# A change to a kernel

A Trainium2 kernel in Tile. Each change is traced through the code before it is run; then its result is given, and at the end why.

## The inputs

From the reference program:

~~~python
D_MODEL = 2048
BATCH = 1
SEQ = 256
DEPTH = 1
DEC_BATCH = 1
DEC_SEQ = 32
PAST_LEN = 128
CHUNK = 64
N_HEADS = 16
QK_NOPE = 128
QK_ROPE = 64
V_HEAD = 128
Q_LORA = 512
KV_LORA = 512
POOL_WINDOWS = (2, 4, 8, 16)
POOL_GROUPS = len(POOL_WINDOWS)
POOL_WIDTH = D_MODEL // 2
POOL_GC = POOL_WIDTH // POOL_GROUPS
POOL_HIST = max(POOL_WINDOWS) - 1
D_FF = 5632
N_BRANCH = 2
D_IN = POOL_WIDTH + Q_LORA + KV_LORA + QK_ROPE + N_BRANCH * D_MODEL
ROPE_THETA = 10000.0
EPS = 1e-6
Q_BLOCK = 128
SM_SCALE = (QK_NOPE + QK_ROPE) ** -0.5
NEG_INF = -1e30
kernel_name = 'hybrid_pool_mla_macaron_stream_step'
_first_inputs = setup_inputs
_narrow_inputs = setup_inputs
~~~

The reference program's inputs, by name, type and shape:

~~~text
x_prompt: float32 [1, 256, 2048]
x_sample: float32 [1, 32, 2048]
cache_ckv: float32 [1, 1, 128, 512]
cache_krope: float32 [1, 1, 128, 64]
state_pool: float32 [1, 1, 15, 1024]
g_ffn1: float32 [1, 2048]
w1_gate: float32 [1, 2048, 5632]
w1_up: float32 [1, 2048, 5632]
w1_down: float32 [1, 5632, 2048]
g_mix: float32 [1, 2048]
w_in: float32 [1, 2048, 6208]
g_q_lat: float32 [1, 512]
g_kv_lat: float32 [1, 512]
w_uq: float32 [1, 512, 16, 192]
w_uk: float32 [1, 512, 16, 128]
w_uv: float32 [1, 512, 16, 128]
w_o_attn: float32 [1, 2048, 2048]
w_pool: float32 [1, 4, 256, 256]
pool_scale: float32 [1, 1024]
w_pool_out: float32 [1, 1024, 2048]
w_out: float32 [1, 2048, 2048]
g_ffn2: float32 [1, 2048]
w2_gate: float32 [1, 2048, 5632]
w2_up: float32 [1, 2048, 5632]
w2_down: float32 [1, 5632, 2048]
g_final: float32 [2048]
~~~

## The kernel

This version passes the check below.

~~~python
from contextlib import ExitStack
import concourse.bass as bass
import concourse.tile as tile
from concourse import mybir
from concourse.masks import make_identity
from concourse._compat import with_exitstack
F32 = mybir.dt.float32
F32R = mybir.dt.float32r
AF = mybir.ActivationFunctionType
ALU = mybir.AluOpType
AX = mybir.AxisListType
P = 128
D = 2048
KD = D // P
SEQ = 256
DEC = 32
T = SEQ + DEC
PAST = 128
S = T + PAST
FF = 5632
KF = FF // P
HEADS = 16
NOPE = 128
ROPE = 64
LAT = 512
KL = LAT // P
WINDOWS = (2, 4, 8, 16)
HIST = 15
EPS = 1e-6
SCALE = (NOPE + ROPE) ** -0.5
CHUNKS = ((0, 11), (11, 22), (22, 33), (33, 44))
TB = T // 3
T_BUFS = 78
RAW_BUFS = 5
SPLIT_BUFS = 4
LOAD_AHEAD = 5
SPLIT_AHEAD = 2
PIECE = 512
WARM = 9
@with_exitstack
def kernel_body(ctx: ExitStack, tc: tile.TileContext, i, o):
    nc = tc.nc
    pe, dve, act, pool, sp = nc.tensor, nc.vector, nc.scalar, nc.gpsimd, nc.sync
    cst = ctx.enter_context(tc.tile_pool(name="cst", bufs=1))
    tp = ctx.enter_context(tc.tile_pool(name="tp", bufs=T_BUFS))
    wraw = ctx.enter_context(tc.tile_pool(name="wraw", bufs=RAW_BUFS))
    wsp = ctx.enter_context(tc.tile_pool(name="wsp", bufs=SPLIT_BUFS))
    sm = ctx.enter_context(tc.tile_pool(name="sm", bufs=4))
    b2 = ctx.enter_context(tc.tile_pool(name="b2", bufs=2))
    b3 = ctx.enter_context(tc.tile_pool(name="b3", bufs=3))
    b4 = ctx.enter_context(tc.tile_pool(name="b4", bufs=4))
    psa = ctx.enter_context(tc.tile_pool(name="psa", bufs=8, space=bass.MemoryType.PSUM))
    hspill = tc.dram_tile([KD, P, T], F32, name="hspill")
    def col(name, dt=F32):
        return tp.tile([P, T], dt, tag="t", name=name)
    def acc():
        return psa.tile([P, 512], F32, tag="acc", name="acc")
    def f(ap):
        return ap.bitcast(F32)
    steps = []
    due = []
    now = [0]
    queued = []
    piece = [None]
    packed = set()
    def step(fn, src=None, n=0, load=None, split=None):
        if src is not None and load is None and queued:
            load = queued.pop(0)
        steps.append((src, n, fn, load, split, piece[0]))
    def later(lag, fn):
        due.append((now[0] + lag, fn))
    def run():
        weighted = [k for k, s in enumerate(steps) if s[0] is not None]
        raws, splits = {}, {}
        at = [0, 0, 0]
        def load_to(n):
            while at[0] < min(n, len(weighted)):
                k = weighted[at[0]]
                src, m, _, extra, _, _ = steps[k]
                if extra is not None:
                    extra()
                raw = wraw.tile([P, 1024], F32, tag="raw", name="raw")
                (act if at[0] < 2 else sp).dma_start(out=raw[:, :m], in_=src)
                raws[k] = raw
                at[0] += 1
        def split_some(n, count):
            while at[1] < min(n, len(weighted)) and count:
                k = weighted[at[1]]
                m, extra = steps[k][1], steps[k][4]
                if k not in splits:
                    if extra is not None:
                        extra()
                    splits[k] = (wsp.tile([P, 1024], F32R, tag="whi", name="whi"),
                                 wsp.tile([P, 1024], F32R, tag="wlo", name="wlo"))
                    at[2] = 0
                c = slice(at[2], m if steps[k][5] is None else min(m, at[2] + steps[k][5]))
                if k in packed:
                    hi, raw = (w[:, c].rearrange("p (j c) -> p j c", c=P) for w in (splits[k][0], raws[k]))
                    split_into(hi[:, :, :64], hi[:, :, 64:], raw[:, :, :64])
                else:
                    split_into(splits[k][0][:, c], splits[k][1][:, c], raws[k][:, c])
                at[2] = c.stop
                count -= 1
                if c.stop == m:
                    raws.pop(k)
                    at[1] += 1
        done = 0
        load_to(LOAD_AHEAD)
        start()
        for k, (src, n, fn, _, _, late) in enumerate(steps):
            now[0] = k
            load_to(done + 1 + LOAD_AHEAD)
            split_some(done + 1, 99)
            if late is None:
                split_some(done + 1 + SPLIT_AHEAD, 99)
            if src is not None:
                fn(*splits.pop(k))
                done += 1
            else:
                fn()
            ready = [d for d in due if d[0] <= k]
            due[:] = [d for d in due if d[0] > k]
            for _, g in ready:
                g()
            if late is not None:
                split_some(done + SPLIT_AHEAD, 1 if src is None else 2)
        while due:
            ready = list(due)
            due.clear()
            for _, g in ready:
                g()
    def mac(out, hi, lo, wcol, xh, xl, first, last):
        c = slice(wcol, wcol + P)
        pe.matmul(out, hi[:, c], xh, start=first, stop=False)
        pe.matmul(out, hi[:, c], xl, start=False, stop=False)
        pe.matmul(out, lo[:, c], xh, start=False, stop=last)
    def linear(blocks, xs, post, lag=1, n=T):
        st = {}
        nk = sum(b[2] for b in blocks)
        def body(k0, kn, hi, lo):
            if "ps" not in st:
                st["ps"] = acc()
                st["n"] = 0
            xh, xl = xs()
            for j in range(kn):
                mac(st["ps"][:, :n], hi, lo, j * P, xh[k0 + j], xl[k0 + j], st["n"] == 0, st["n"] == nk - 1)
                st["n"] += 1
            if st["n"] == nk:
                later(lag, lambda: post(st["ps"]))
        for src, k0, kn in blocks:
            step(lambda hi, lo, k0=k0, kn=kn: body(k0, kn, hi, lo), src, kn * P)
    def halves(w, m):
        return [(w[m, 0], 0, 8), (w[m, 1], 8, 8)]
    def split_act(src, scale_col, name):
        hi, lo = col(name + "h", F32R), col(name + "l", F32R)
        act.activation(hi, src, AF.Copy, scale=scale_col)
        dve.scalar_tensor_tensor(out=lo, in0=src, scalar=scale_col, in1=f(hi), op0=ALU.mult, op1=ALU.subtract)
        return hi, lo
    def split_into(hi, lo, src):
        act.copy(hi, src)
        dve.tensor_tensor(out=lo, in0=src, in1=f(hi), op=ALU.subtract)
    def split_dve(src, name):
        hi, lo = col(name + "h", F32R), col(name + "l", F32R)
        dve.tensor_copy(hi, src)
        dve.tensor_tensor(out=lo, in0=src, in1=f(hi), op=ALU.subtract)
        return hi, lo
    def square_into(st, src, apart=False):
        sq = col("sq")
        act.activation(sq, src, AF.Square)
        if "ss" not in st:
            st["ss"] = [sq]
        elif apart:
            st["ss"].append(sq)
        else:
            dve.tensor_tensor(out=st["ss"][0], in0=st["ss"][0], in1=sq, op=ALU.add)
    def keep_warm(n):
        ps = acc()
        for _ in range(n):
            pe.matmul(ps[:, :P], ones, ones, start=True, stop=True)
    def norm_part(st, x, first, last, cols):
        if first:
            st["sum"] = acc()
        for j in range(3):
            pe.matmul(st["sum"][:TB, j : j + 1], x[:, cols[j]], ones[:, 0:1],
                      start=first and j == 0, stop=last and j == 2)
    def norm_sum(st, width, cols):
        for n in range(st.get("done", 0), len(st["ss"])):
            norm_part(st, st["ss"][n], n == 0, n == len(st["ss"]) - 1, cols)
        ps = st["sum"]
        v = sm.tile([TB, 3], F32, tag="v", name="v")
        dve.tensor_scalar(v, ps[:TB, 0:3], 1.0 / width, EPS, op0=ALU.mult, op1=ALU.add)
        r = sm.tile([TB, 3], F32, tag="r3", name="r3")
        pool.tensor_tensor(out=r, in0=v, in1=mhalf, op=ALU.pow)
        st["r3"] = r
    blocks3 = [slice(j * TB, (j + 1) * TB) for j in range(3)]
    every3 = [slice(j, T, 3) for j in range(3)]
    def norm_spread(st):
        ps = acc()
        for j, c in enumerate(blocks3):
            pe.matmul(ps[:, c], st["r3"][:, j : j + 1].to_broadcast([TB, P]), ident[:TB, :TB], start=True, stop=True)
        st["r"] = ps[:, :T]
    def norm(st, width, name, scale=1.0):
        norm_sum(st, width, every3)
        r = st["r3"]
        if scale != 1.0:
            pool.tensor_scalar_mul(out=r, in0=r, scalar1=scale)
        through = tc.dram_tile([TB, 3], F32, name=name)
        sp.dma_start(out=through, in_=r)
        st["r"] = col("r")
        sp.dma_start(out=st["r"], in_=through.rearrange("p j -> (p j)").unsqueeze(0).to_broadcast([P, T]))
    def rope_rows(hd):
        return slice(64 * (hd % 2), 64 * (hd % 2) + 64)
    ident = cst.tile([P, P], F32, name="ident")
    ones = cst.tile([P, P], F32, name="ones")
    mhalf = cst.tile([TB, 3], F32, name="mhalf")
    prompt_p = [[cst.tile([P, (b + 1) * P], F32, name=f"p{q}{b}") for b in range(2)] for q in range(2)]
    gains = {n: cst.tile([P, w], F32, name=n) for n, w in
             (("g1", KD), ("gm", KD), ("g2", KD), ("gf", KD), ("gq", KL), ("gkv", KL), ("psc", 8))}
    cosT = cst.tile([P, T], F32, name="cosT")
    sinT = cst.tile([P, T], F32, name="sinT")
    inv16 = cst.tile([P, 4, 16], F32, name="inv16")
    hist = cst.tile([P, 8, HIST], F32, name="hist")
    krz = [cst.tile([P, S], F32, name=f"krz{j}") for j in range(2)]
    krh = cst.tile([P, SEQ], F32R, name="krh")
    krl = [cst.tile([P, SEQ], F32R, name=f"krl{j}") for j in range(2)]
    ckvh = cst.tile([P, KL, S], F32R, name="ckvh")
    ckvl = cst.tile([P, KL, S], F32R, name="ckvl")
    ckvn = cst.tile([P, KL, P], F32R, name="ckvn")
    pfar = cst.tile([P, P], F32, name="pfar")
    pnew = cst.tile([P, P], F32, name="pnew")
    osam = cst.tile([P, P], F32, name="osam")
    h = {}
    x1, x2, x3 = ({}, {}), ({}, {}), ({}, {})
    n1, n2, n3, n4, nkv, nq = {}, {}, {}, {}, {}, {}
    def enter(k, src, gain, xs, st):
        xs[0][k], xs[1][k] = split_act(src, gain[:, k : k + 1], "x")
        square_into(st, src)
    def ffn(wg, wu, wd, xs, st, last, name, together=None):
        extra = [lambda: norm(st, D, name)]
        ahead = False
        for c, (f0, f1) in enumerate(CHUNKS):
            mid = ({}, {})
            sv = {}
            def post_g(ps, m, sv=sv):
                z = col("z")
                dve.tensor_tensor(out=z, in0=ps[:, :T], in1=st["r"], op=ALU.mult)
                sv[m] = col("s")
                act.activation(sv[m], z, AF.Silu)
            def post_u(ps, m, sv=sv, mid=mid):
                u = col("u")
                dve.tensor_tensor(out=u, in0=ps[:, :T], in1=st["r"], op=ALU.mult)
                g = col("g")
                dve.tensor_tensor(out=g, in0=u, in1=sv.pop(m), op=ALU.mult)
                mid[0][m], mid[1][m] = split_dve(g, "m")
            if together is not None and c == 0:
                f0 += 2
                together(post_g, post_u)
            for m in range(f0, f1):
                for w, post in ((wg, post_g), (wu, post_u)):
                    linear(halves(w, m), lambda: xs, lambda ps, m=m, post=post: post(ps, m),
                           lag=5 if extra else 3 if ahead else 1)
                    ahead = bool(extra)
                    if extra:
                        step(extra.pop())
            f0 = CHUNKS[c][0]
            for m in range(KD):
                blocks = []
                k = f0
                while k < f1:
                    n = min(6, f1 - k)
                    blocks.append((wd[m, :, k * P : (k + n) * P], k, n))
                    k += n
                def post_d(ps, m=m, fin=(c == len(CHUNKS) - 1)):
                    dve.scalar_tensor_tensor(out=h[m], in0=ps[:, :T], scalar=0.5, in1=h[m], op0=ALU.mult, op1=ALU.add)
                    if fin:
                        last(m)
                linear(blocks, lambda mid=mid: mid, post_d)
    def start():
        dve.memset(ones, 1.0)
        act.copy(pfar, ones)
        keep_warm(WARM)
        make_identity(nc, ident)
        dve.memset(mhalf, -0.5)
        for p in prompt_p:
            for b in range(2):
                dve.memset(p[b][0:64, b * P + 64 :], 0.0)
        for j in range(2):
            other = slice(64 - 64 * j, 128 - 64 * j)
            pool.memset(krz[j][other], 0.0)
            pool.memset(f(krl[j][other]), 0.0)
        pool.memset(pnew[64:], 0.0)
    def load_gains():
        for n in ("gm", "g2", "gf", "gq", "gkv", "psc"):
            sp.dma_start(out=gains[n], in_=i[n])
    def first_tiles(post_g, post_u):
        ps = []
        def load_x(k):
            if k == 0:
                sp.dma_start(out=gains["g1"], in_=i["g1"])
            h[k] = col("h")
            sp.dma_start(out=h[k], in_=i["x"][:, k, :])
        def split_x(k):
            g = gains["g1"][:, k : k + 1]
            if k:
                x1[0][k], x1[1][k] = split_act(h[k], g, "x")
                return
            hi, lo = x1[0][k], x1[1][k] = col("xh", F32R), col("xl", F32R)
            dve.tensor_scalar_mul(out=hi, in0=h[k], scalar1=g)
            dve.scalar_tensor_tensor(out=lo, in0=h[k], scalar=g, in1=f(hi), op0=ALU.mult, op1=ALU.subtract)
        def body(k, hi, lo):
            if k == 0:
                ps.extend(acc() for _ in range(4))
            c = [slice(j * P, j * P + P) for j in range(4)]
            xh, xl = x1[0][k], x1[1][k]
            if k < 2:
                for j in range(4):
                    pe.matmul(ps[j][:, :T], hi[:, c[j]], xh, start=k == 0, stop=False)
                    pe.matmul(ps[j][:, :T], hi[:, c[j]], xl, start=False, stop=False)
                for j in range(4):
                    pe.matmul(ps[j][:, :T], lo[:, c[j]], xh, start=False, stop=False)
            else:
                for j in range(4):
                    mac(ps[j][:, :T], hi, lo, j * P, xh, xl, False, k == KD - 1)
            square_into(n1, h[k])
            if k == KD - 1:
                for j, post in enumerate((post_g, post_g, post_u, post_u)):
                    later(7, lambda j=j, post=post: post(ps[j], j % 2))
        for k in range(KD):
            step(lambda hi, lo, k=k: body(k, hi, lo), i["ws"][k], 512, lambda k=k: load_x(k), lambda k=k: split_x(k))
        queued.append(load_gains)
        for t, n in ((cosT, "cos"), (sinT, "sin"), (inv16, "inv16"), (hist, "hist")):
            queued.append(lambda t=t, n=n: sp.dma_start(out=t, in_=i[n]))
        queued.append(lambda: [sp.dma_start(out=krz[j][rope_rows(j), T:], in_=i["krpast"][rope_rows(j)]) for j in range(2)])
    def to_mix(m):
        enter(m, h[m], gains["gm"], x2, n2)
        pool.dma_start(out=hspill[m], in_=h[m])
        del h[m]
    ffn(i["wg1"], i["wu1"], i["wd1"], x1, n1, to_mix, "r1", together=first_tiles)
    pooled = ({}, {})
    def past_latents():
        act.activation(ckvn[:, :, 2 * DEC :], ones[:, : 2 * DEC].unsqueeze(1).to_broadcast([P, KL, 2 * DEC]), AF.Copy, scale=0.0)
        for k in range(KL):
            c = b4.tile([P, PAST], F32, tag="kn", name="past")
            sp.dma_start(out=c, in_=i["ckvpast"][:, k, :])
            act.copy(ckvh[:, k, T:], c)
            dve.tensor_tensor(out=ckvl[:, k, T:], in0=c, in1=f(ckvh[:, k, T:]), op=ALU.subtract)
    def post_z(ps, j):
        g, w = j // 2, WINDOWS[j // 2]
        z = b4.tile([P, SEQ + DEC + 2 * HIST], F32, tag="kn", name="z")
        pool.memset(z[:, 0:HIST], 0.0)
        pool.tensor_copy(z[:, HIST + SEQ : 2 * HIST + SEQ], hist[:, j, :])
        parts = ((HIST, 0, SEQ), (2 * HIST + SEQ, SEQ, DEC))
        for a, t0, n in parts:
            dve.tensor_tensor(out=z[:, a : a + n], in0=ps[:, t0 : t0 + n], in1=n2["r"][:, t0 : t0 + n], op=ALU.mult)
        width = SEQ + DEC + 2 * HIST
        cur, k = z, 1
        while k < w:
            nxt = b3.tile([P, width], F32, tag="vs", name="win")
            lo = 2 * k - 1
            pool.tensor_tensor(out=nxt[:, lo:], in0=cur[:, lo:], in1=cur[:, lo - k : width - k], op=ALU.add)
            cur, k = nxt, 2 * k
        pool.dma_start(out=o["pool"][:, j, 0, :], in_=z[:, SEQ : SEQ + HIST])
        pool.dma_start(out=o["pool"][:, j, 1, :], in_=z[:, width - HIST :])
        def finish():
            pd = col("pd")
            dve.tensor_tensor(out=pd[:, 0:16], in0=cur[:, HIST : HIST + 16], in1=inv16[:, g, :], op=ALU.mult)
            dve.tensor_tensor(out=pd[:, 0:16], in0=pd[:, 0:16], in1=z[:, HIST : HIST + 16], op=ALU.subtract)
            for a, t0, n in ((HIST + 16, 16, SEQ - 16), parts[1]):
                dve.scalar_tensor_tensor(out=pd[:, t0 : t0 + n], in0=cur[:, a : a + n], scalar=1.0 / w,
                                         in1=z[:, a : a + n], op0=ALU.mult, op1=ALU.subtract)
            pooled[0][j], pooled[1][j] = split_dve(pd, "pl")
        later(3, finish)
    x2s = lambda: x2
    for j in range(8):
        linear(halves(i["wz"], j), x2s, lambda ps, j=j: post_z(ps, j), lag=5 if j == 0 else 3 if j == 1 else 1)
        if j == 0:
            step(lambda: norm(n2, D, "r2"))
    vkv, vq, ckvf = {}, {}, {}
    qlat = ({}, {})
    def post_kv(ps, k):
        vkv[k] = col("vkv")
        dve.tensor_tensor(out=vkv[k], in0=ps[:, :T], in1=n2["r"], op=ALU.mult)
        square_into(nkv, vkv[k])
    def post_q(ps, k):
        v = col("vq")
        dve.tensor_tensor(out=v, in0=ps[:, :T], in1=n2["r"], op=ALU.mult)
        square_into(nq, v)
        qlat[0][k], qlat[1][k] = split_act(v, gains["gq"][:, k : k + 1], "ql")
    def rope_swap(ps):
        sw = col("sw")
        for q in range(4):
            a, b = 32 * q, 32 * (q ^ 1)
            act.copy(sw[a : a + 32], ps[b : b + 32, :T])
        return sw
    def rope(ps, cs, out):
        rope_sum(ps, rope_swap(ps), cs, out)
    def rope_sum(ps, sw, cs, out):
        dve.tensor_tensor(out=out, in0=ps[:, :T], in1=cs[0], op=ALU.mult)
        dve.tensor_tensor(out=sw, in0=sw, in1=cs[1], op=ALU.mult)
        dve.tensor_tensor(out=out, in0=out, in1=sw, op=ALU.add)
    def angles(r):
        cs = (col("cr"), col("sr"))
        pool.tensor_tensor(out=cs[0], in0=cosT, in1=r, op=ALU.mult)
        pool.tensor_tensor(out=cs[1], in0=sinT, in1=r, op=ALU.mult)
        return cs
    def half_linear(blocks, xs, post):
        ps = []
        def body(k0, kn, hi):
            if not ps:
                ps.append(acc())
            xh, xl = xs()
            for j in range(kn):
                for n, x in enumerate((xh, xl)):
                    pe.matmul(ps[0][:, :T], hi[:, j * P : j * P + P], x[k0 + j], start=k0 + j + n == 0,
                              stop=k0 + j == KD - 1 and n == 1)
            if k0 + kn == KD:
                later(1, lambda: post(ps[0]))
        for src, k0, kn in blocks:
            packed.add(len(steps))
            step(lambda hi, lo, k0=k0, kn=kn: body(k0, kn, hi), src, kn * P)
    def post_kr(ps):
        k, v, s = col("krn"), col("krv"), col("krs")
        for a, b in ((0, 64), (64, 0)):
            act.copy(s[a : a + 64], ps[b : b + 64, :T])
        dve.tensor_tensor(out=v, in0=ps[:, :T], in1=s, op=ALU.add)
        cs = angles(n2["r"])
        def turn():
            sw = rope_swap(v)
            def keep():
                rope_sum(v, sw, cs, k)
                pool.dma_start(out=o["krope"], in_=k[0:64])
                def parts():
                    act.copy(krh, k[:, :SEQ])
                    for j in range(2):
                        rows = rope_rows(j)
                        act.copy(krz[j][rows, :T], k[rows])
                    def lows():
                        for j in range(2):
                            rows = rope_rows(j)
                            dve.tensor_tensor(out=krl[j][rows], in0=k[rows, :SEQ], in1=f(krh[rows]), op=ALU.subtract)
                    later(1, lows)
                later(1, parts)
            later(1, keep)
        later(1, turn)
    def make_ckv(k):
        c = col("ckvf")
        dve.scalar_tensor_tensor(out=c, in0=vkv[k], scalar=gains["gkv"][:, k : k + 1], in1=nkv["r"],
                                 op0=ALU.mult, op1=ALU.mult)
        split_into(ckvh[:, k, :T], ckvl[:, k, :T], c)
        pool.dma_start(out=o["ckv"][:, k, :], in_=c)
        act.copy(ckvn[:, k, 0:DEC], f(ckvh[:, k, SEQ:T]))
        act.copy(ckvn[:, k, DEC : 2 * DEC], f(ckvl[:, k, SEQ:T]))
    half_linear(halves(i["wkr"], 0), x2s, post_kr)
    for k in range(KL):
        linear(halves(i["wkv"], k), x2s, lambda ps, k=k: post_kv(ps, k))
    step(past_latents)
    for k in range(KL):
        linear(halves(i["wq"], k), x2s, lambda ps, k=k: post_q(ps, k))
        if k == 1:
            step(lambda: norm(nkv, LAT, "rkv"))
        if k == 2:
            step(lambda: [later(3 * k + 2, lambda k=k: make_ckv(k)) for k in range(KL)])
    mixed = ({}, {})
    def pool_mix(gg, hi, lo):
        prev = None
        for g2 in range(2):
            for mt in range(2):
                ps = acc()
                j = 4 * gg + 2 * g2 + mt
                for kt in range(2):
                    kk = 4 * gg + 2 * g2 + kt
                    mac(ps[:, :T], hi, lo, ((g2 * 2 + mt) * 2 + kt) * P, pooled[0][kk], pooled[1][kk], kt == 0, kt == 1)
                if prev:
                    mix_out(*prev)
                prev = (ps, j)
        later(1, lambda: mix_out(*prev))
    def mix_out(ps, j):
        mixed[0][j], mixed[1][j] = split_act(ps[:, :T], gains["psc"][:, j : j + 1], "mx")
    ga, sb, gate = {}, {}, {}
    qcs = []
    def post_gate(ps, to, m):
        z = col("zg")
        dve.tensor_tensor(out=z, in0=ps[:, :T], in1=n2["r"], op=ALU.mult)
        to[m] = col("sg")
        act.activation(to[m], z, AF.Sigmoid)
    def post_a(ps, m):
        ga[m] = col("ga")
        dve.tensor_tensor(out=ga[m], in0=ps[:, :T], in1=gate.pop(m), op=ALU.mult)
    for m in range(KD):
        linear(halves(i["wga"], m), x2s, lambda ps, m=m: post_gate(ps, gate, m))
        if m < 2:
            step(lambda hi, lo, m=m: pool_mix(m, hi, lo), i["wpool"][m], 1024)
            continue
        if m == 2:
            step(lambda: norm(nq, LAT, "rq", SCALE))
        for k in range(3) if m == 2 else (m,):
            linear([(i["wpo"][k], 0, 8)], lambda: mixed, lambda ps, k=k: post_a(ps, k))
            if m == 2 and k == 2:
                step(lambda: qcs.append(angles(nq["r"])))
    for m in range(KD):
        linear(halves(i["wgb"], m), x2s, lambda ps, m=m: post_gate(ps, sb, m))
    qn, qr, kn, vt, vs = {}, {}, {}, {}, {}
    qns, qrs, kns, pr, pts = {}, {}, {}, {}, {}
    oh = ({}, {})
    def q_rope(pair, hi, lo):
        ps = acc()
        for kt in range(KL):
            mac(ps[:, :T], hi, lo, kt * P, qlat[0][kt], qlat[1][kt], kt == 0, kt == KL - 1)
        def post():
            qr[pair] = col("qr")
            rope(ps, qcs[0], qr[pair])
            def split():
                qrs[pair] = b2.tile([P, 2, P], F32R, tag="qrs", name="qrs")
                for j, (a, b) in enumerate(((0, 64), (64, 0))):
                    split_into(qrs[pair][a : a + 64, j, :], qrs[pair][b : b + 64, j, :], qr[pair][a : a + 64, P:SEQ])
            later(1, split)
        later(1, post)
    def q_nope(pair, j, hi, lo):
        ps = acc()
        for kt in range(KL):
            mac(ps[:, :T], hi, lo, (j * KL + kt) * P, qlat[0][kt], qlat[1][kt], kt == 0, kt == KL - 1)
        def post():
            hd = 2 * pair + j
            qn[hd] = col("qn")
            dve.tensor_tensor(out=qn[hd], in0=ps[:, :T], in1=nq["r"], op=ALU.mult)
            def split():
                qns[hd] = b4.tile([P, 2, P], F32R, tag="qns", name="qns")
                split_into(qns[hd][:, 0, :], qns[hd][:, 1, :], qn[hd][:, P:SEQ])
            later(1, split)
        later(1, post)
    def k_nope(pair, j, hi, lo):
        ps = acc()
        for kt in range(KL):
            mac(ps[:, :S], hi, lo, (j * KL + kt) * P, ckvh[:, kt, :], ckvl[:, kt, :], kt == 0, kt == KL - 1)
        def post():
            hd = 2 * pair + j
            kn[hd] = b4.tile([P, S], F32, tag="kn", name="kn")
            act.copy(kn[hd], ps[:, :S])
            kns[hd] = b2.tile([P, 2, SEQ], F32R, tag="kns", name="kns")
            split_into(kns[hd][:, 0, :], kns[hd][:, 1, :], ps[:, :SEQ])
        later(1, post)
    def values(pair, s, hi, lo):
        if pair not in vt:
            vt[pair] = b2.tile([P, 2, 2 * P], F32, tag="v", name="v")
            vs[pair] = b3.tile([P, 2, 2 * P], F32, tag="vs", name="vs")
        ps = acc()
        for kt in range(KL):
            c = slice(kt * 256, (kt + 1) * 256)
            first, last = kt == 0, kt == KL - 1
            if s == 3:
                a = ckvn[:, kt, :]
                pe.matmul(ps[:, :256], a, hi[:, c], start=first, stop=False)
                pe.matmul(ps[:, :256], a, lo[:, c], start=False, stop=last)
            else:
                r0 = T if s == 2 else s * P
                a, b = ckvh[:, kt, r0 : r0 + P], ckvl[:, kt, r0 : r0 + P]
                pe.matmul(ps[:, :256], a, hi[:, c], start=first, stop=False)
                pe.matmul(ps[:, :256], b, hi[:, c], start=False, stop=False)
                pe.matmul(ps[:, :256], a, lo[:, c], start=False, stop=last)
        if s == 3:
            act.copy(vs[pair][:, 1, :], ps[:, :256])
        elif s == 2:
            dve.tensor_copy(vs[pair][:, 0, :], ps[:, :256])
        elif s:
            dve.tensor_copy(vt[pair][:, 1, :], ps[:, :256])
        else:
            act.copy(vt[pair][:, 0, :], ps[:, :256])
    def softmax(parts):
        n = len(parts)
        nb = sm.tile([P, 2], F32, tag="nb", name="nb")
        su = sm.tile([P, 2], F32, tag="su", name="su")
        rs = sm.tile([P, 2], F32, tag="rs", name="rs")
        seen = []
        for b, (p, s, low, high) in enumerate(parts):
            rows = ((0, P, low),) if low == high else ((0, 64, low), (64, P, high))
            seen += [(p[r0:r1, :nk], s[r0:r1, :nk], nb[r0:r1, b : b + 1], su[r0:r1, b : b + 1]) for r0, r1, nk in rows]
        for _, s, m, _ in seen:
            dve.tensor_reduce(out=m, in_=s, axis=AX.X, op=ALU.max, negate=True)
        for p, s, m, t in seen:
            act.activation(p, s, AF.Exp, bias=m, accum_out=t)
        def divide():
            dve.reciprocal(rs[:, :n], su[:, :n])
            for b, (p, _, _, _) in enumerate(parts):
                dve.tensor_scalar_mul(out=p, in0=p, scalar1=rs[:, b : b + 1])
        later(1, divide)
    def scores(hd):
        outs = (acc()[:, :P], acc()[:, : 2 * P])
        pe.matmul(outs[0], qn[hd][:, :P], kn[hd][:, :P], start=True, stop=False)
        pe.matmul(outs[0], qr[hd // 2][:, :P], krz[hd % 2][:, :P], start=False, stop=True)
        q, k, r = qns.pop(hd), kns.pop(hd), qrs[hd // 2]
        pe.matmul(outs[1], q[:, 0, :], k[:, 0, :], start=True, stop=False)
        pe.matmul(outs[1], q[:, 0, :], k[:, 1, :], start=False, stop=False)
        pe.matmul(outs[1], q[:, 1, :], k[:, 0, :], start=False, stop=False)
        pe.matmul(outs[1], r[:, hd % 2, :], krh, start=False, stop=False)
        pe.matmul(outs[1], r[:, hd % 2, :], krl[hd % 2], start=False, stop=True)
        p = prompt_p[hd % 2]
        softmax([(p[b], outs[b], b * P + 64, b * P + P) for b in range(2)])
        pr[hd] = p
    def transposes(hd):
        p0, p1 = pr.pop(hd)
        pt = acc()
        pe.transpose(out=pt[:, 0:P], in_=p0, identity=ident)
        pe.transpose(out=pt[:, P : 2 * P], in_=p1[:, 0:P], identity=ident)
        pe.transpose(out=pt[:, 2 * P : 3 * P], in_=p1[:, P:], identity=ident)
        pts[hd] = b2.tile([P, 3 * P], F32, tag="pts", name="pts")
        act.copy(pts[hd], pt[:, : 3 * P])
    def attend(hd):
        v = vt[hd // 2]
        c = slice((hd % 2) * P, (hd % 2) * P + P)
        pt = pts.pop(hd)
        ops = acc()
        pe.matmul(ops[:, 0:SEQ], v[:, 0, c], pt[:, :SEQ], start=True, stop=False)
        pe.matmul(ops[:, P:SEQ], v[:, 1, c], pt[:, SEQ:], start=False, stop=True)
        hi, lo = col("oh", F32R), col("ol", F32R)
        oh[0][hd], oh[1][hd] = hi, lo
        act.copy(hi[:, :SEQ], ops[:, :SEQ])
        dve.tensor_tensor(out=lo[:, :SEQ], in0=ops[:, :SEQ], in1=f(hi[:, :SEQ]), op=ALU.subtract)
    def quad(n):
        return [(slice(32 * j, 32 * j + 32), 4 * n + j) for j in range(4)]
    def scores4(n):
        ps = acc()
        out = ps[:, : S - SEQ]
        for r, hd in quad(n):
            pe.matmul(out[r], qn[hd][:, SEQ:T], kn[hd][:, SEQ:], start=True, stop=False)
        for r, hd in quad(n):
            pe.matmul(out[r], qr[hd // 2][:, SEQ:T], krz[hd % 2][:, SEQ:], start=False, stop=True)
        pr["new"] = b2.tile([P, S - SEQ], F32, tag="s", name="s")
        softmax([(pr["new"], out, S - SEQ, S - SEQ)])
    def transposes4():
        p = pr.pop("new")
        pt = acc()
        pe.transpose(out=pt[:, 0:P], in_=p[:, DEC:], identity=ident)
        pe.transpose(out=pt[0:DEC, P : 2 * P], in_=p[:, :DEC], identity=ident)
        act.copy(pfar, pt[:, 0:P])
        for a in (0, DEC):
            act.copy(pnew[a : a + DEC], pt[0:DEC, P : 2 * P])
    def attend4(n):
        ps = acc()
        for r, hd in quad(n):
            c = slice((hd % 2) * P, (hd % 2) * P + P)
            pe.matmul(ps[r, :P], pfar[:, r], vs[hd // 2][:, 0, c], start=True, stop=False)
        for r, hd in quad(n):
            c = slice((hd % 2) * P, (hd % 2) * P + P)
            pe.matmul(ps[r, :P], pnew[:, r], vs[hd // 2][:, 1, c], start=False, stop=True)
        act.copy(osam, ps[:, :P])
    def spread4(n):
        ps = acc()
        pe.transpose(out=ps[:, :P], in_=osam, identity=ident)
        for r, hd in quad(n):
            hi, lo = oh[0][hd][:, SEQ:T], oh[1][hd][:, SEQ:T]
            act.copy(hi, ps[:, r])
            dve.tensor_tensor(out=lo, in0=ps[:, r], in1=f(hi), op=ALU.subtract)
    NP = HEADS // 2
    held = {}
    units = {"r": q_rope, "k": k_nope, "q": q_nope, "v": values}
    sources = {"r": ("wuqr", 512), "k": ("wuk", 1024), "q": ("wuqn", 1024), "v": ("wuv", 1024)}
    def proj(pair, *parts):
        for what, *rest in parts:
            def body(*w, what=what, rest=rest):
                if w:
                    held[what] = w
                units[what](pair, *rest, *held[what])
            n, width = sources[what]
            if rest and rest[0]:
                step(body)
            else:
                step(body, i[n][pair], width)
    mg = ({}, {})
    bps = {}
    def post_b(ps, m):
        t = col("tb")
        dve.tensor_tensor(out=t, in0=ps[:, :T], in1=sb.pop(m), op=ALU.mult)
        dve.tensor_tensor(out=t, in0=t, in1=ga.pop(m), op=ALU.add)
        mg[0][m], mg[1][m] = split_dve(t, "mg")
    def wo_part(m, half, q):
        def body(*w):
            if w:
                held[m, half] = w
            if half == q == 0:
                bps[m] = acc()
            for j in range(4 * q, 4 * q + 4):
                k = 8 * half + j
                mac(bps[m][:, :T], *held[m, half], j * P, oh[0][k], oh[1][k], k == 0, k == 15)
            if half == q == 1:
                later(1, lambda: post_b(bps.pop(m), m))
        if q:
            step(body)
        else:
            step(body, i["wo"][m, half], 1024)
    def wo_parts(*parts):
        for m, half, q in parts:
            wo_part(m, half, q)
    AHEAD = (((("r",), ("q", 0)), (("q", 1), ("v", 0), ("v", 1))),
             ((("k", 0), ("k", 1)), (("v", 2), ("v", 3))))
    FILL = ((((0, 0, 0),), ((0, 0, 1),)), (((1, 0, 0), (1, 0, 1)), ((2, 0, 0), (2, 0, 1))))
    def fill(hd, n):
        if hd // 2 + 1 < NP:
            proj(hd // 2 + 1, *AHEAD[hd % 2][n])
        else:
            wo_parts(*FILL[hd % 2][n])
    piece[0] = PIECE
    proj(0, ("r",), ("q", 0), ("q", 1), ("k", 0), ("k", 1), ("v", 0), ("v", 1), ("v", 2), ("v", 3))
    for hd in range(HEADS + 1):
        old, four = hd - 1, hd and hd % 4 == 0
        if hd:
            step(lambda old=old: transposes(old))
        if four:
            step(transposes4)
        if hd < HEADS:
            step(lambda hd=hd: scores(hd))
            if hd % 4 == 3:
                step(lambda hd=hd: scores4(hd // 4))
            fill(hd, 0)
            if hd > 4 and hd % 4 == 1:
                step(lambda hd=hd: spread4(hd // 4 - 1))
        else:
            wo_parts((3, 0, 0), (3, 0, 1))
        if hd:
            step(lambda old=old: attend(old))
        if four:
            step(lambda old=old: attend4(old // 4))
        if hd < HEADS:
            fill(hd, 1)
        else:
            wo_parts((0, 1, 0))
            step(lambda old=old: spread4(old // 4))
    wo_parts((1, 1, 0), (0, 1, 1), (1, 1, 1))
    piece[0] = None
    hre = {}
    def reload(m):
        hre[m] = col("hre")
        sp.dma_start(out=hre[m], in_=hspill[m])
    for m in range(KD):
        wo_parts(*((m, half, q) for half in range(m < 4, 2 if m > 1 else 0) for q in range(2)))
        if m >= 8:
            step(lambda m=m: [reload(2 * (m - 8)), reload(2 * (m - 8) + 1)])
    def post_out(ps, m):
        h[m] = hre[m]
        dve.tensor_tensor(out=h[m], in0=ps[:, :T], in1=h[m], op=ALU.add)
        enter(m, h[m], gains["g2"], x3, n3)
    for m in range(KD):
        linear(halves(i["wout"], m), lambda: mg, lambda ps, m=m: post_out(ps, m))
    def to_end(m):
        square_into(n4, h[m], apart=m == KD - 1)
        if m == KD - 2:
            norm_part(n4, n4["ss"][0], True, False, blocks3)
            n4["done"] = 1
        act.activation(h[m], h[m], AF.Copy, scale=gains["gf"][:, m : m + 1])
    ffn(i["wg2"], i["wu2"], i["wd2"], x3, n3, to_end, "r3")
    def finish():
        keep_warm(4)
        norm_sum(n4, D, blocks3)
        keep_warm(4)
        norm_spread(n4)
        m = 0
        for k, n in enumerate((1, 1, 2, 2, 3, 3, 3, 1)):
            y = wraw.tile([P, 1024], F32, tag="raw", name="y")
            for q in range(n):
                dve.tensor_tensor(out=y[:, q * T : (q + 1) * T], in0=h[m + q], in1=n4["r"], op=ALU.mult)
            (act if k % 2 else sp).dma_start(out=o["y"][:, m : m + n, :], in_=y[:, : n * T])
            m += n
    step(lambda: None)
    step(lambda: None)
    step(finish)
    with tc.manual_schedule():
        run()
def _blocks(w):
    k, m = w.shape
    return w.reshape(k // 1024, 8, 128, m // 128, 128).transpose(3, 0, 2, 1, 4).reshape(m // 128, k // 1024, 128, 1024)
def _rows(w):
    k, m = w.shape
    return w.reshape(k // 128, 128, m // 128, 128).transpose(2, 1, 0, 3).reshape(m // 128, 128, k)
def _cols(g):
    return g.reshape(-1, 128).T
def _layout(np, a):
    a = {k: np.asarray(v) for k, v in a.items()}
    x = np.concatenate([a["x_prompt"][0], a["x_sample"][0]], axis=0)
    out = {"x": x.T.reshape(KD, 128, T).transpose(1, 0, 2)}
    for n in (1, 2):
        out[f"wg{n}"] = _blocks(a[f"w{n}_gate"][0])
        out[f"wu{n}"] = _blocks(a[f"w{n}_up"][0])
        out[f"wd{n}"] = _rows(a[f"w{n}_down"][0])
    out["ws"] = np.concatenate([a["w1_gate"][0][:, :256], a["w1_up"][0][:, :256]], axis=1).reshape(KD, 128, 512)
    w = a["w_in"][0]
    out["wz"] = _blocks(w[:, 0:1024])
    out["wq"] = _blocks(w[:, 1024:1536])
    out["wkv"] = _blocks(w[:, 1536:2048])
    kr = w[:, 2048:2112]
    out["wkr"] = _blocks(np.concatenate([kr, kr], axis=1))
    out["wga"] = _blocks(w[:, 2112:4160])
    out["wgb"] = _blocks(w[:, 4160:6208])
    def pairs(u):
        return u.reshape(4, 128, 8, 2, 128).transpose(2, 1, 3, 0, 4).reshape(8, 128, 1024)
    uq = a["w_uq"][0]
    out["wuqn"] = pairs(uq[:, :, :NOPE])
    out["wuqr"] = uq[:, :, NOPE:].reshape(4, 128, 8, 128).transpose(2, 1, 0, 3).reshape(8, 128, 512)
    out["wuk"] = pairs(a["w_uk"][0])
    out["wuv"] = a["w_uv"][0].reshape(4, 128, 8, 256).transpose(2, 1, 0, 3).reshape(8, 128, 1024)
    out["wpool"] = a["w_pool"][0].reshape(2, 2, 2, 128, 2, 128).transpose(0, 3, 1, 4, 2, 5).reshape(2, 128, 1024)
    out["wpo"] = _rows(a["w_pool_out"][0])
    out["wo"] = _blocks(a["w_o_attn"][0])
    out["wout"] = _blocks(a["w_out"][0])
    for n, g in (("g1", "g_ffn1"), ("gm", "g_mix"), ("g2", "g_ffn2"), ("gq", "g_q_lat"), ("gkv", "g_kv_lat"),
                 ("psc", "pool_scale")):
        out[n] = _cols(a[g][0])
    out["gf"] = _cols(a["g_final"])
    out["hist"] = a["state_pool"][0, 0].T.reshape(8, 128, HIST).transpose(1, 0, 2)
    out["ckvpast"] = a["cache_ckv"][0, 0].T.reshape(KL, 128, PAST).transpose(1, 0, 2)
    out["krpast"] = np.tile(a["cache_krope"][0, 0].T, (2, 1))
    half = ROPE // 2
    inv = np.float32(10000.0) ** (-np.arange(half, dtype=np.float32) * np.float32(2.0) / np.float32(ROPE))
    pos = np.concatenate([np.arange(SEQ), PAST + np.arange(DEC)]).astype(np.float32)
    ang = (pos[:, None] * inv[None, :]).T
    out["cos"] = np.tile(np.cos(ang), (4, 1))
    out["sin"] = np.tile(np.concatenate([-np.sin(ang), np.sin(ang)]), (2, 1))
    cnt = np.minimum(np.arange(16)[None, :] + 1, np.array(WINDOWS)[:, None]).astype(np.float32)
    out["inv16"] = np.broadcast_to(np.float32(1.0) / cnt, (128, 4, 16))
    return {k: np.ascontiguousarray(v, dtype=np.float32) for k, v in out.items()}
_OUTS = {"y": (128, KD, T), "ckv": (128, KL, T), "krope": (64, T), "pool": (128, 8, 2, HIST)}
def kernel(**inputs):
    import numpy as np
    import concourse.bacc as bacc
    from concourse.bass_utils import run_bass_kernel_spmd
    nc = bacc.Bacc("TRN2", target_bir_lowering=False, num_devices=1)
    arrays = _layout(np, inputs)
    i = {n: nc.dram_tensor(f"in_{n}", a.shape, F32, kind="ExternalInput").ap() for n, a in arrays.items()}
    o = {n: nc.dram_tensor(f"out_{n}", s, F32, kind="ExternalOutput").ap() for n, s in _OUTS.items()}
    with tile.TileContext(nc) as tc:
        kernel_body(tc, i, o)
    r = run_bass_kernel_spmd(nc, [{f"in_{n}": a for n, a in arrays.items()}], core_ids=[0]).results[0]
    def rows(name, width):
        v = r[f"out_{name}"]
        return v.transpose(2, 1, 0).reshape(T, width)
    y, ckv, kr = rows("y", D), rows("ckv", LAT), r["out_krope"].T
    pl = r["out_pool"].transpose(2, 3, 1, 0).reshape(2, HIST, 1024)
    return (
        y[None, :SEQ], y[None, SEQ:],
        ckv[None, None, :SEQ], kr[None, None, :SEQ], pl[None, 0:1],
        ckv[None, None, SEQ:], kr[None, None, SEQ:], pl[None, 1:2],
    )
~~~

## The check

Each version is built for the chip and then run in the instruction-level simulator with its race detector on. The run must end, and the outputs must be finite and agree with the reference within bounds. A version can fail by a data race, a semaphore race, a deadlock, NaN or inf, wrong values, a read of memory that it has not written, or a refusal by the build. The simulator fills memory that was never written with NaN and refuses most reads of bytes that still belong to an earlier tile. Tile gives a tile its slot at its first write; tiles of one tag take their slots in the order in which the code first writes them, while other ready work may be reordered; a deadlock over slots is found when the kernel is built.

## Change 1, to the kernel above

~~~diff
--- before.py
+++ after.py
@@ -30,7 +30,7 @@
 SCALE = (NOPE + ROPE) ** -0.5
 CHUNKS = ((0, 11), (11, 22), (22, 33), (33, 44))
 TB = T // 3
-T_BUFS = 78
+T_BUFS = 75
 RAW_BUFS = 5
 SPLIT_BUFS = 4
 LOAD_AHEAD = 5
@@ -225,9 +225,11 @@
     krl = [cst.tile([P, SEQ], F32R, name=f"krl{j}") for j in range(2)]
     ckvh = cst.tile([P, KL, S], F32R, name="ckvh")
     ckvl = cst.tile([P, KL, S], F32R, name="ckvl")
-    ckvn = cst.tile([P, KL, P], F32R, name="ckvn")
+    cfar = cst.tile([P, LAT], F32, name="cfar")
+    cnew = cst.tile([DEC, LAT], F32, name="cnew")
+    olt = cst.tile([P, KL, P], F32, name="olt")
     pfar = cst.tile([P, P], F32, name="pfar")
-    pnew = cst.tile([P, P], F32, name="pnew")
+    pnew = cst.tile([DEC, P], F32, name="pnew")
     osam = cst.tile([P, P], F32, name="osam")
     h = {}
     x1, x2, x3 = ({}, {}), ({}, {}), ({}, {})
@@ -288,7 +290,6 @@
             other = slice(64 - 64 * j, 128 - 64 * j)
             pool.memset(krz[j][other], 0.0)
             pool.memset(f(krl[j][other]), 0.0)
-        pool.memset(pnew[64:], 0.0)
     def load_gains():
         for n in ("gm", "g2", "gf", "gq", "gkv", "psc"):
             sp.dma_start(out=gains[n], in_=i[n])
@@ -337,13 +338,14 @@
         del h[m]
     ffn(i["wg1"], i["wu1"], i["wd1"], x1, n1, to_mix, "r1", together=first_tiles)
     pooled = ({}, {})
+    past = {}
     def past_latents():
-        act.activation(ckvn[:, :, 2 * DEC :], ones[:, : 2 * DEC].unsqueeze(1).to_broadcast([P, KL, 2 * DEC]), AF.Copy, scale=0.0)
         for k in range(KL):
             c = b4.tile([P, PAST], F32, tag="kn", name="past")
             sp.dma_start(out=c, in_=i["ckvpast"][:, k, :])
             act.copy(ckvh[:, k, T:], c)
             dve.tensor_tensor(out=ckvl[:, k, T:], in0=c, in1=f(ckvh[:, k, T:]), op=ALU.subtract)
+            past[k] = c
     def post_z(ps, j):
         g, w = j // 2, WINDOWS[j // 2]
         z = b4.tile([P, SEQ + DEC + 2 * HIST], F32, tag="kn", name="z")
@@ -448,8 +450,12 @@
                                  op0=ALU.mult, op1=ALU.mult)
         split_into(ckvh[:, k, :T], ckvl[:, k, :T], c)
         pool.dma_start(out=o["ckv"][:, k, :], in_=c)
-        act.copy(ckvn[:, k, 0:DEC], f(ckvh[:, k, SEQ:T]))
-        act.copy(ckvn[:, k, DEC : 2 * DEC], f(ckvl[:, k, SEQ:T]))
+        ckvf[k] = c
+    def by_key(to, rows, part):
+        ps = acc()
+        for k in range(KL):
+            pe.transpose(out=ps[:rows, k * P : (k + 1) * P], in_=part(k), identity=ident)
+        act.copy(to, ps[:rows, :LAT])
     half_linear(halves(i["wkr"], 0), x2s, post_kr)
     for k in range(KL):
         linear(halves(i["wkv"], k), x2s, lambda ps, k=k: post_kv(ps, k))
@@ -499,7 +505,11 @@
                 step(lambda: qcs.append(angles(nq["r"])))
     for m in range(KD):
         linear(halves(i["wgb"], m), x2s, lambda ps, m=m: post_gate(ps, sb, m))
-    qn, qr, kn, vt, vs = {}, {}, {}, {}, {}
+        if m == 0:
+            step(lambda: by_key(cfar, P, past.pop))
+        if m == 1:
+            step(lambda: by_key(cnew, DEC, lambda k: ckvf.pop(k)[:, SEQ:T]))
+    qn, qr, kn, vt, wv = {}, {}, {}, {}, {}
     qns, qrs, kns, pr, pts = {}, {}, {}, {}, {}
     oh = ({}, {})
     def q_rope(pair, hi, lo):
@@ -542,26 +552,14 @@
     def values(pair, s, hi, lo):
         if pair not in vt:
             vt[pair] = b2.tile([P, 2, 2 * P], F32, tag="v", name="v")
-            vs[pair] = b3.tile([P, 2, 2 * P], F32, tag="vs", name="vs")
         ps = acc()
         for kt in range(KL):
             c = slice(kt * 256, (kt + 1) * 256)
-            first, last = kt == 0, kt == KL - 1
-            if s == 3:
-                a = ckvn[:, kt, :]
-                pe.matmul(ps[:, :256], a, hi[:, c], start=first, stop=False)
-                pe.matmul(ps[:, :256], a, lo[:, c], start=False, stop=last)
-            else:
-                r0 = T if s == 2 else s * P
-                a, b = ckvh[:, kt, r0 : r0 + P], ckvl[:, kt, r0 : r0 + P]
-                pe.matmul(ps[:, :256], a, hi[:, c], start=first, stop=False)
-                pe.matmul(ps[:, :256], b, hi[:, c], start=False, stop=False)
-                pe.matmul(ps[:, :256], a, lo[:, c], start=False, stop=last)
-        if s == 3:
-            act.copy(vs[pair][:, 1, :], ps[:, :256])
-        elif s == 2:
-            dve.tensor_copy(vs[pair][:, 0, :], ps[:, :256])
-        elif s:
+            a, b = ckvh[:, kt, s * P : s * P + P], ckvl[:, kt, s * P : s * P + P]
+            pe.matmul(ps[:, :256], a, hi[:, c], start=kt == 0, stop=False)
+            pe.matmul(ps[:, :256], b, hi[:, c], start=False, stop=False)
+            pe.matmul(ps[:, :256], a, lo[:, c], start=False, stop=kt == KL - 1)
+        if s:
             dve.tensor_copy(vt[pair][:, 1, :], ps[:, :256])
         else:
             act.copy(vt[pair][:, 0, :], ps[:, :256])
@@ -632,16 +630,29 @@
         pe.transpose(out=pt[:, 0:P], in_=p[:, DEC:], identity=ident)
         pe.transpose(out=pt[0:DEC, P : 2 * P], in_=p[:, :DEC], identity=ident)
         act.copy(pfar, pt[:, 0:P])
-        for a in (0, DEC):
-            act.copy(pnew[a : a + DEC], pt[0:DEC, P : 2 * P])
+        act.copy(pnew, pt[0:DEC, P : 2 * P])
+    def weights4(n):
+        for pair in (2 * n, 2 * n + 1):
+            wv[pair] = b2.tile([P, KL, 2 * P], F32, tag="wv", name="wv")
+            sp.dma_start(out=wv[pair], in_=i["wuv"][pair].rearrange("p (k c) -> p k c", k=KL))
+    def latent4():
+        ps = acc()
+        pe.matmul(ps[:, :LAT], pfar, cfar, start=True, stop=False)
+        pe.matmul(ps[:, :LAT], pnew, cnew, start=False, stop=True)
+        for j, t in enumerate((cosT, sinT)):
+            dve.tensor_copy(t[:, : 2 * P], ps[:, 2 * j * P : 2 * (j + 1) * P])
+    def turn4():
+        ps = acc()
+        for k in range(KL):
+            pe.transpose(out=ps[:, k * P : (k + 1) * P], in_=(cosT, sinT)[k // 2][:, k % 2 * P : k % 2 * P + P],
+                         identity=ident)
+        act.copy(olt, ps[:, :LAT].rearrange("p (k c) -> p k c", k=KL))
     def attend4(n):
         ps = acc()
-        for r, hd in quad(n):
-            c = slice((hd % 2) * P, (hd % 2) * P + P)
-            pe.matmul(ps[r, :P], pfar[:, r], vs[hd // 2][:, 0, c], start=True, stop=False)
-        for r, hd in quad(n):
-            c = slice((hd % 2) * P, (hd % 2) * P + P)
-            pe.matmul(ps[r, :P], pnew[:, r], vs[hd // 2][:, 1, c], start=False, stop=True)
+        for k in range(KL):
+            for r, hd in quad(n):
+                c = slice((hd % 2) * P, (hd % 2) * P + P)
+                pe.matmul(ps[r, :P], olt[:, k, r], wv[hd // 2][:, k, c], start=k == 0, stop=k == KL - 1)
         act.copy(osam, ps[:, :P])
     def spread4(n):
         ps = acc()
@@ -690,8 +701,7 @@
     def wo_parts(*parts):
         for m, half, q in parts:
             wo_part(m, half, q)
-    AHEAD = (((("r",), ("q", 0)), (("q", 1), ("v", 0), ("v", 1))),
-             ((("k", 0), ("k", 1)), (("v", 2), ("v", 3))))
+    AHEAD = (((("r",), ("q", 0)), (("q", 1), ("v", 0))), ((("v", 1), ("k", 0)), (("k", 1),)))
     FILL = ((((0, 0, 0),), ((0, 0, 1),)), (((1, 0, 0), (1, 0, 1)), ((2, 0, 0), (2, 0, 1))))
     def fill(hd, n):
         if hd // 2 + 1 < NP:
@@ -699,39 +709,46 @@
         else:
             wo_parts(*FILL[hd % 2][n])
     piece[0] = PIECE
-    proj(0, ("r",), ("q", 0), ("q", 1), ("k", 0), ("k", 1), ("v", 0), ("v", 1), ("v", 2), ("v", 3))
+    proj(0, ("r",), ("q", 0), ("q", 1), ("k", 0), ("k", 1), ("v", 0), ("v", 1))
     for hd in range(HEADS + 1):
-        old, four = hd - 1, hd and hd % 4 == 0
+        old, four, n = hd - 1, hd and hd % 4 == 0, hd // 4 - 1
         if hd:
             step(lambda old=old: transposes(old))
         if four:
             step(transposes4)
+        if hd > 4 and hd % 4 == 1:
+            step(turn4)
         if hd < HEADS:
             step(lambda hd=hd: scores(hd))
             if hd % 4 == 3:
-                step(lambda hd=hd: scores4(hd // 4))
+                step(lambda hd=hd: (scores4(hd // 4), weights4(hd // 4)))
             fill(hd, 0)
-            if hd > 4 and hd % 4 == 1:
-                step(lambda hd=hd: spread4(hd // 4 - 1))
+            if hd > 4 and hd % 4 == 2:
+                step(lambda n=n: spread4(n))
         else:
             wo_parts((3, 0, 0), (3, 0, 1))
         if hd:
             step(lambda old=old: attend(old))
         if four:
-            step(lambda old=old: attend4(old // 4))
+            step(latent4)
+        if hd > 4 and hd % 4 == 1:
+            step(lambda n=n: attend4(n))
         if hd < HEADS:
             fill(hd, 1)
-        else:
-            wo_parts((0, 1, 0))
-            step(lambda old=old: spread4(old // 4))
-    wo_parts((1, 1, 0), (0, 1, 1), (1, 1, 1))
+    wo_parts((0, 1, 0))
+    step(turn4)
+    wo_parts((1, 1, 0))
+    step(lambda: attend4(3))
+    wo_parts((2, 1, 0))
+    step(lambda: spread4(3))
+    wo_parts((0, 1, 1), (1, 1, 1), (2, 1, 1))
     piece[0] = None
     hre = {}
     def reload(m):
         hre[m] = col("hre")
         sp.dma_start(out=hre[m], in_=hspill[m])
     for m in range(KD):
-        wo_parts(*((m, half, q) for half in range(m < 4, 2 if m > 1 else 0) for q in range(2)))
+        wo_parts(*((m, half, q) for half in range(m < 4, 2 if m > 2 else 0) for q in range(2)))
         if m >= 8:
             step(lambda m=m: [reload(2 * (m - 8)), reload(2 * (m - 8) + 1)])
     def post_out(ps, m):
~~~

### Trace

1. The diff, hunk by hunk.
 - `T_BUFS` 78 to 75: slots of tag `t` in pool `tp`, [128, 288] F32, 1152 bytes each.
 - `ckvn` removed; `cfar` [128, 512], `cnew` [32, 512], `olt` [128, 4, 128] added; `pnew` becomes [32, 128].
 - The memset of `pnew[64:]` removed.
 - `past_latents`: the fill of `ckvn` removed; tiles of tag `kn` kept in `past`.
 - `make_ckv`: copies into `ckvn` removed; `ckvf[k] = c` keeps a `t` tile. `by_key` added: four transposes into one PSUM bank, one copy.
 - The `wgb` loop: `by_key` after m = 0 (`past`) and after m = 1 (`ckvf`).
 - `values`: cases s = 2 and 3 and tag use `vs` removed.
 - `weights4`, `latent4`, `turn4` added; `attend4` rewritten; tag `wv` in `b2`; `cosT` and `sinT` reused as storage.
 - `AHEAD`, the head loop, the tail and the `wo_parts` of m = 2 rescheduled.

2. Space, in bytes per partition. The old `cst` is about 30816: matrices 4128, gains 352, angles 2304, `inv16` and `hist` 736, `krz`/`krh`/`krl` 6400, `ckvh` and `ckvl` 13312, `ckvn` 2048, the last three 1536. `tp` is 78 × 1152 = 89856, `wraw` 20480, `wsp` 32768, `sm` 640, `b2` 14592, `b3` 6144, `b4` 10752. The old total is 206048. The change adds 6144 − 2048 in `cst` and 8192 for `wv`, removes 3456 from `tp`, and lets `vs` shrink from 2048 to 318 × 4 = 1272 (1280 padded), saving 2304. The new total is 212576. The Trainium skill's SBUF page gives about 208 KiB usable, so it fits by a few hundred bytes.

3. `past` tiles. Could a later `kn` tile need their slots before `by_key(cfar)`? Tag `kn` has 4 slots; the eight `z` tiles come before, and four `past` tiles fill the slots. The next `kn` tile is `kn[hd]` in `k_nope`, in `proj(0, ...)`, after the whole `wgb` loop. `past.pop(k)` is called in `by_key` after m = 0. That closes.

4. `by_key` itself. Inputs are F32 with F32 `ident`, output 4 × 128 = 512 columns of one bank, which is legal width. For `cnew` the input is [128, 32], the output is 32 partitions, and `cnew` has 32. `cfar` is written whole before `latent4` reads it. Each transpose flags its own write and nothing accumulates, so the shared bank is harmless.

5. `ckvf` tiles. These are `col("ckvf")` tiles of tag `t`. Previously their last accesses were `split_into` and the output DMA, so they fell free within a few steps. Now `step(lambda: by_key(cnew, DEC, lambda k: ckvf.pop(k)[:, SEQ:T]))` reads all four after `wgb` m = 1. They therefore stay live through the whole `wga` loop. Does tag `t`, with three slots fewer, have room?

6. Live `t` tiles in the `wga` loop, from m = 3 on:
 - `x2`: 16 hi and 16 lo, read by every `wga` and `wgb` linear: 32.
 - `qlat`: `post_q` for k = 0..3, hi and lo, read later by `q_rope` and `q_nope`: 8.
 - `mixed`: j = 0..7, hi and lo, read by every `wpo` linear: 16.
 - `n2["r"]` and `nq["r"]`: 2.
 - `qcs[0]`, the two angle tiles: 2.
 - `ckvf`: 4, new.
 The base was 60 and becomes 64. `pooled`, `vkv`, `nkv["r"]` and the square sums have had their last reads. `ga[m]` accumulates one tile per m, since `post_b` pops it only in the output projection. `make_ckv` runs with lags 2, 5, 8 and 11 after `wq`, so all four tiles exist well before m = 10.

7. Trips by hand. Steps per m are `wga` block 0, block 1, `wpo`. `post_gate(m)` has lag 1 after block 1, so it runs after the `wpo(m)` step; `post_a(m)` runs after block 0 of m + 1.
 - Middle, m = 9: `post_gate(9)` finds `ga` 0..8, nine tiles, then allocates `zg` and `sg`: 64 + 9 + 2 = 75. All slots are taken.
 - m = 10: `ga` 0..9 gives 64 + 10 = 74; `zg` is the 75th, `sg` would be the 76th. `act.activation(to[m], z, AF.Sigmoid)` needs `sg` while `z` is still its input, so `zg` cannot be released first.
 - Last, m = 14: `ga` 0..13 plus `zg` and `sg` would be 80.
 The old code at the same place needs 60 + 14 + 2 = 76, below 78, which agrees with the passing constant.

8. Can anything free a slot at m = 10? `x2` waits for `wgb` m = 15, `mixed` for `wpo` m = 15, `qlat`, `qcs` and `nq["r"]` for the head projections, `ga` for `post_b`, `ckvf` for `by_key` after `wgb` m = 1. All lie later in the code. Could the transposes be pulled earlier by reordering? They write a tile of tag `acc`, with 8 slots first written in code order. Between `wga(10)` and `by_key(cnew)` stand far more than 8 `acc` tiles, and the gate banks are emptied by `post_gate`, whose `zg` and `sg` need `t` slots. So even reordered work stops: the `sg` tile waits for `by_key`, which waits for `acc` slots, which wait for later `t` slots behind `sg`. The cycle has no exit.

9. The `wgb` end, for completeness: at `post_gate(13)` the base is 60 without `ckvf`, plus 13 `sb`, `zg` and `sg`, which makes 75. That place fits exactly, as the lower constant would suggest; the `wga` loop is the one that does not.

10. Remaining places. `pnew` is [32, 128], written by one copy and read with `cnew` [32, 512], so the contraction is 32 on both sides. `cosT` and `sinT` are last used as angles in `angles(nq["r"])`, long before `latent4`. `olt` is written before `attend4` in code order, and `wv` has two slots per quad, read in `attend4` before the next `weights4` writes. The four row groups in `attend4` start at partitions 0, 32, 64 and 96, separate quadrants of a bank; the PSUM page says groups in different quadrants are independent. No fault was found there.

11. Weighing. The only fault found is over slots of tag `t`: 76 needed at m = 10 and 75 present, with the holders released only by later work. It does not depend on timing, and it is met when the build places tiles, before the simulator runs. The forecast is a deadlock.

Verdict before the run: it deadlocks (chance of passing: 5 in 100).

### Result

The version deadlocked.

~~~text
DeadlockException: Deadlock detected!
Tile sg_11926 (needed by I-11927, InstActivation from kernel.py::491) is waiting for a slot of tag 't' of pool 'tp' (bufs=75); all of that tag's slots are held by ckvf_10706, ckvf_10827, ckvf_10947, ckvf_11040, cr_11146, ga_11105, ga_11138, ga_11150, ga_11273, ga_11371, ga_11469, ga_11567, ga_11665, ga_11763, ga_11861, mxh_10801, mxh_10812, mxh_10823, mxh_10867, mxh_10921, mxh_10932, mxh_10943, mxh_10987, mxl_10802, mxl_10813, mxl_10824, mxl_10868, mxl_10922, mxl_10933, mxl_10944, mxl_10988, qlh_10520, qlh_10577, qlh_10647, qlh_10747, qll_10521, qll_10578, qll_10648, qll_10748, r_11038, r_9485 [cut]
Tile raw_11991 (needed by I-11992, InstDMACopy from kernel.py::83) is waiting for a slot of tag 'raw' (without tag= or offset=, a tile's tag is its name) of pool 'wraw' (bufs=5); all of that tag's slots are held by raw_11830, raw_11863, raw_11893, raw_11928, raw_11961.
If the tiles on a line above must be live at the same time, raise bufs= for their tag or give some of them another tag.
  line 845, in kernel: with tile.TileContext(nc) as tc:
~~~

## Trying a fix

Steps 7 and 8 found it: `sg_11926` lacks a `t` slot at `wga` m = 10, with ten `ga` and four `ckvf` tiles among the 75. Early release leaves 76 at m = 14, so the repair also defers the two `angles` tiles; `wout` and the tail need mending too.

~~~diff
--- before.py
+++ after.py
@@ -503,11 +503,11 @@
             linear([(i["wpo"][k], 0, 8)], lambda: mixed, lambda ps, k=k: post_a(ps, k))
             if m == 2 and k == 2:
-                step(lambda: qcs.append(angles(nq["r"])))
+                step(lambda: by_key(cnew, DEC, lambda k: ckvf.pop(k)[:, SEQ:T]))
     for m in range(KD):
         linear(halves(i["wgb"], m), x2s, lambda ps, m=m: post_gate(ps, sb, m))
         if m == 0:
             step(lambda: by_key(cfar, P, past.pop))
-        if m == 1:
-            step(lambda: by_key(cnew, DEC, lambda k: ckvf.pop(k)[:, SEQ:T]))
+        if m == KD - 1:
+            step(lambda: qcs.append(angles(nq["r"])))
     qn, qr, kn, vt, wv = {}, {}, {}, {}, {}
     qns, qrs, kns, pr, pts = {}, {}, {}, {}, {}
@@ -740,6 +740,6 @@
     wo_parts((1, 1, 0))
     step(lambda: attend4(3))
+    step(lambda: spread4(3))
     wo_parts((2, 1, 0))
-    step(lambda: spread4(3))
     wo_parts((0, 1, 1), (1, 1, 1), (2, 1, 1))
     piece[0] = None
@@ -757,5 +757,6 @@
         enter(m, h[m], gains["g2"], x3, n3)
     for m in range(KD):
-        linear(halves(i["wout"], m), lambda: mg, lambda ps, m=m: post_out(ps, m))
+        linear(halves(i["wout"], m), lambda: mg, lambda ps, m=m: post_out(ps, m),
+               lag=2 * (KD - m) - 3 if m in (12, 13) else 1)
     def to_end(m):
         square_into(n4, h[m], apart=m == KD - 1)
~~~

The `wga` peak falls to 75 and `wgb` to 73. `post_out(12)` and `post_out(13)`, which would need 76 and 78, now follow block 0 of `wout` m = 15, which frees 16 `mg` tiles. `spread4(3)` now precedes the fifth weight split, which waits for `wo_parts((0, 1, 1))`. The second reload at m = 13 still waits for `oh` tiles, and space stays within a few hundred bytes. These tight places leave a moderate risk. Chance of passing: 75 in 100.

The patched version passed the check.

The run confirms that the three hunks together pass; it was not on a chip, and tested no hunk alone, so the need for the `wout` and tail hunks rests on counts from the code. The patch cures the fault and keeps `T_BUFS = 75`. It gives up early `angles`, prompt `post_out(12)` and `post_out(13)`, and the work between `attend4(3)` and `spread4(3)`. "The `wga` peak falls to 75": it is 58 + 14 + 2 = 74.

## Why change 1 failed

A tile keeps its slot until its last access, and an operation's input and output hold slots together; the rule comes from the message and the code. Before the change, `ckvf` tiles were released within a few steps and tag `t` had 78 slots, which covered the peak at m = 14. The lower constant and the long-lived tiles are each too much there.

On a chip. The build stops while the instructions are being ordered, so no program exists and nothing reaches a chip.

The trace in hindsight. The forecast was right. Steps 5 to 8 decided it.

Step 5, "through the whole `wga` loop": three of the four `ckvf` tiles are first written inside that loop, the last at m = 2. Step 6, "lags 2, 5, 8 and 11 after `wq`": the step is queued at `k == 2`, before the `wq` blocks of k = 3. Step 7, "Last, m = 14": `KD` is 16, so the last trip is m = 15; m = 14 is the peak, since `mixed` has its last reads in `wpo` 15, before `post_gate(15)`.

Step 9's "the lower constant would suggest" holds for `wgb` only: step 11 omits that 75 slots fail at m = 14 without `ckvf` too. Nor did the trace count tag `t` in the `wout` loop, where `post_out(13)` reaches 78 in the kernel before the change. Nor did it count the four slots of `whi` and `wlo` in the tail: after `wo_parts((2, 1, 0))` three `wo` weights are still held, one more is split, and the next split waits for `wo_parts((0, 1, 1))`, which needs `spread4(3)`, written behind that split. `tc.manual_schedule()`, which fixes each engine's order here, settles the doubt of step 8 over reordering. The sum of 212576 bytes in step 2 recounts correctly.

To carry over. When a change keeps a pooled tile for a later reader or lowers `bufs` of its tag, count the live tiles of that tag at the peak trip of every loop that uses the tag, including an operation's input and output together. If it does both, count each of the two edits alone as well.
